# A change to a kernel

A Trainium2 kernel in Tile. Each change is traced through the code before it is run; then its result is given, and at the end why.

## The inputs

From the reference program:

~~~python
D_MODEL = 1024
BATCH = 1
SEQ = 256
DEPTH = 1
D_CONV = D_MODEL
CONV_WIDTH = 3
N_HEADS = 16
HEAD_DIM = 64
D_ATTN = N_HEADS * HEAD_DIM
ATTN_PATTERNS = ((128, 1), (512, 4), (2048, 16))
QB = 128
IN_COLS = 4 * D_CONV + 4 * D_ATTN + 2 * D_MODEL
EPS = 1e-6
DEPTH_2 = 2
N_MEM = 256
MAIN_W = 3 * D_MODEL // 4
N_HEADS_2 = MAIN_W // HEAD_DIM
MEM_HEADS = 4
MEM_W = D_MODEL - MAIN_W
MEM_HEAD_DIM = MEM_W // MEM_HEADS
MIX_W = MAIN_W + MEM_W
NSA_KV_HEADS = 1
NSA_KV_W = NSA_KV_HEADS * HEAD_DIM
CMP_LEN = 32
CMP_STRIDE = 16
CMP_HIDDEN = 4 * HEAD_DIM
SLC_BLOCK = 64
SLC_TOPK = 16
WINDOW = 512
NSA_Q_CHUNK = 64
FORCE_SCORE = 1.0e4
MOBA_BLOCK = 256
MOBA_TOPK = 3
MOBA_Q_CHUNK = 8
REL_BUCKETS = 32
REL_MAX_DIST = 128
D_FF = 2816
CONV_W = 3
N_A = DEPTH_2 // 2
N_B = DEPTH_2 - N_A
ALPHA = (2.0 * DEPTH_2) ** 0.25
BETA = (8.0 * DEPTH_2) ** -0.25
LN_EPS = 1e-5
NEG_INF = -1e30
TINY = 1e-30
A_IN = sum(A_IN_SIZES)
B_IN_SIZES = (MAIN_W, MEM_W)
B_IN = sum(B_IN_SIZES)
def setup_inputs(seed=0):
    out = dict(first_inputs(seed))
    for name, value in second_inputs(seed + 1).items():
        if name != "x":
            out[name + "_2"] = value
    return out
def setup_inputs(seed=0):
    import zlib
    import numpy as np
    out = dict(_drawn_inputs(seed))
    spreads = {}
    factors = {'norm_g': 3.77,
     'b_merge': 8.0,
     'final_g': 2.834,
     'a_cmp_pe_k_2': 8.0,
     'a_cmp_w1_k_2': 3.04,
     'a_cmp_w2_k_2': 3.168,
     'a_cmp_pe_v_2': 5.93,
     'a_w_mem_kv_2': 2.859,
     'b_w_mem_kv_2': 2.878,
     'ffn_conv_b_2': 8.0}
    for name, (base, spread) in spreads.items():
        noise = np.random.default_rng([zlib.crc32(name.encode()), seed]).standard_normal(out[name].shape)
        drawn = base * np.exp(spread * noise) if base else spread * noise
        out[name] = jnp.asarray(drawn.astype(out[name].dtype))
    for name, factor in factors.items():
        out[name] = (out[name] * factor).astype(out[name].dtype)
    return out
~~~

## The kernel

This version passes the check below. Parts that the changes do not touch are left out, as marked.

~~~python
import math
from contextlib import ExitStack, nullcontext
import numpy as np
import concourse.bass as bass
import concourse.tile as tile
from concourse import mybir
from concourse._compat import with_exitstack
F32 = mybir.dt.float32
F32R = mybir.dt.float32r
AF = mybir.ActivationFunctionType
OP = mybir.AluOpType
AX = mybir.AxisListType
S = 256
D = 1024
KD = D // 128
H1 = 16
H2 = 12
DFF = 2816
MF = DFF // 128
NCMP = 15
ALPHA = 4.0 ** 0.25
LN_EPS = 1e-5
RMS_EPS = 1e-6
NEG = -1e30
TINY = 1e-30
BIG = 3e38
GELU_C = math.sqrt(2.0 / math.pi)
KO = {"o": [0, 1, 2, 3, 4, 5, 6, 7], "a": [6, 7, 0, 1, 2, 3, 4, 5], "b": [6, 7, 0, 1, 2, 3, 4, 5]}
OUT_ORDER = [(0, 0), (2, 0), (0, 1), (2, 1), (1, 0), (1, 1), (3, 0), (3, 1)]
TOK_FIRST = (False, True)
def ffn_order(l):
    tok = TOK_FIRST[l]
    o = [("fx", 0), ("fx", 1)] if tok else []
    for m in range(MF):
        o += [("fa", m)] if m > 1 or not tok else []
        o += [("fb", m)]
        if 1 <= m < MF - 2:
            o.append(("fo", m - 1))
    return o + [("fo", m) for m in range(MF - 3, MF)]
# ... lines 40 to 67 left out
def pack(inp):
    def colw(w, c0, n=128):
        return w[:, c0:c0 + n].reshape(KD, 128, n).transpose(1, 0, 2)
    def colx(w, c0, i, ko=None):
        ko = list(range(8)) if ko is None else ko
        a = w[:, c0:c0 + 256].reshape(KD, 128, 256)
        return a[ko[4 * i:4 * i + 4]].transpose(1, 0, 2)
# ... lines 75 to 142 left out
def alibi_tiles():
    p = np.arange(128)[:, None]
    j = np.arange(256)[None, :]
    dl = 128 + p - j
    c = ((dl >= 0) & (dl <= 128)).astype(np.float64) + ((dl >= 0) & (dl % 4 == 0)) \
        + ((dl >= 0) & (dl % 16 == 0))
    slopes = np.exp2(-8.0 * np.arange(1, H1 + 1) / H1)
    out = np.empty((128, H1, 256), np.float32)
    for h in range(H1):
        b = -slopes[h] * dl + np.log(np.maximum(c, 1.0))
        out[:, h] = np.where(c > 0, b, NEG)
    return out
def bucket_onehot():
    n = np.arange(256)
    nf = np.maximum(n, 1).astype(np.float32)
    large = 16 + (np.log(nf / np.float32(16)) / np.float32(math.log(128 / 16))
                  * np.float32(16)).astype(np.int32)
    bk = np.where(n < 16, n, np.minimum(large, 31))
    oh = np.zeros((33, 384), np.float32)
    for i in range(384):
        d = 255 - i
        oh[bk[d] if d >= 0 else 32, i] = 1.0
    return oh
def feat_vecs(inp):
    g = {k: np.asarray(v) for k, v in inp.items()}
    def fm(a):
        a = a.reshape(-1, a.shape[-1] // 128, 128)
        return a.transpose(2, 1, 0).reshape(128, -1)
# ... lines 171 to 179 left out
FV_N = 504
def select_mat():
    m = np.zeros((128, 32), np.float32)
    for p in range(128):
        m[p, p % 32] = 1.0
    return m
@with_exitstack
def tile_net(ctx, tc, wpack, x, gvec, normg, fvec, alibi, onehot, relb, sel, out):
    nc = tc.nc
    PE, DVE, ACT, POOL, SP = nc.tensor, nc.vector, nc.scalar, nc.gpsimd, nc.sync
    UNITS = plan()
    RB, HB, LA = 5, 6, 9
    PRI = 600
    LOW = 64
    NWARM = 12
    const = ctx.enter_context(tc.tile_pool(name="const", bufs=1))
    wp = ctx.enter_context(tc.tile_pool(name="wp", bufs=1))
    big = ctx.enter_context(tc.tile_pool(name="big", bufs=1))
    wk = ctx.enter_context(tc.tile_pool(name="wk", bufs=3))
    ps = ctx.enter_context(tc.tile_pool(name="ps", bufs=2, space=bass.MemoryType.PSUM))
    scratch = nc.dram_tensor("rel_rows", (H2, 128, 384), F32, kind="Internal").ap()
    raw, hl = {}, {}
    st = {"dma": 0, "prep": 0, "ptr": 0, "hold": []}
    def issue_after(ins):
        return tc.issue_after(ins.ins) if ins is not None else nullcontext()
    def is_raw(i):
        return UNITS[i][0] in ("w1k", "w1v")
    def dma_to(n):
        while st["dma"] <= min(n, len(UNITS) - 1):
            i = st["dma"]
            raw[i] = wp.tile([128, 1024], F32, name="raw", tag="raw", bufs=RB)
            SP.dma_start(raw[i], wpack[i])
            st["dma"] += 1
    def at(*name):
        return UNITS.index(name)
# ... lines 215 to 219 left out
    def pair(i):
        for k in free:
            if free[k] and any(a <= i < b for a, b in spans.get(k, [(0, len(UNITS))])):
                free[k] -= 1
                kind[i] = k
                if k == "w":
                    return [wp.tile([128, 1024], F32R, name=n, tag=n, bufs=HB) for n in ("whi", "wlo")]
                t = big.tile([128, 2, 1024], F32R, name="w" + k[:2], tag=k[:2], bufs=2)
                return [t[:, 0, :], t[:, 1, :]]
# ... lines 229 to 247 left out
    def take(*name):
        i = st["ptr"]
        assert UNITS[i] == name, (UNITS[i], name)
        st["ptr"] += 1
        prep_to(i + LA)
        if is_raw(i):
            return i, raw[i]
        return i, hl[i]
    def drop(i):
        if is_raw(i):
            del raw[i]
            dma_to(i + RB)
        else:
            del hl[i]
            free[kind.pop(i)] += 1
    def view(w, kind):
        if kind == "W":
            return w.rearrange("p (k c) -> p k c", k=8)
        if kind == "X":
            return w.rearrange("p (k c) -> p k c", k=4)
        return w
    def mm_w(out_ps, w, X):
        hi, lo = view(w[0], "W"), view(w[1], "W")
        xh, xl = X
        n = 0
        for k in range(8):
            PE.matmul(out_ps, hi[:, k], xh[k], start=(k == 0), stop=False)
            PE.matmul(out_ps, lo[:, k], xh[k], start=False, stop=False)
        for k in range(8):
            PE.matmul(out_ps, hi[:, k], xl[k], start=False, stop=(k == 7))
    def mm_x(out_ps, w, X, ks, tb, start, stop):
        hi, lo = view(w[0], "X"), view(w[1], "X")
        xh, xl = X
        t = slice(128 * tb, 128 * tb + 128)
        for n, k in enumerate(ks):
            PE.matmul(out_ps, xh[k][:, t], hi[:, n], start=(start and n == 0), stop=False)
            PE.matmul(out_ps, xh[k][:, t], lo[:, n], start=False, stop=False)
        for n, k in enumerate(ks):
            PE.matmul(out_ps, xl[k][:, t], hi[:, n], start=False, stop=(stop and n == len(ks) - 1))
    def bank(tag, shape=(128, 512)):
        return ps.tile(list(shape), F32, name=tag, tag=tag, bufs=2)
    def tmp(tag, bufs=2, dt=F32, n=256):
        return wk.tile([128, n], dt, name=tag, tag=tag, bufs=bufs)
    ident = const.tile([128, 128], F32, name="ident")
# ... lines 292 to 294 left out
    fv = const.tile([128, FV_N], F32, name="fv")
    selm = const.tile([128, 32], F32, name="selm")
    ohs = wk.tile([128, 512], F32, name="P", tag="P", bufs=4)[0:33, 0:384]
    rls = const.tile([33, H2], F32, name="rls")
    mhalf = const.tile([128, 1], F32, name="mhalf")
    POOL.memset(mhalf, -0.5)
    xt = big.tile([128, 2, D], F32, name="xt")
    gb = None
    def load_gb(rows, late=False):
        t = big.tile([128, 2, D], F32, name="gb", tag="gb")
        if late:
            behind(t[:, 0, 0:1])
        for i, r in enumerate(rows):
            POOL.dma_start(t[:, i, :], bass.AP(tensor=gvec.tensor, offset=gvec.offset + r * D,
                                               ap=[[0, 128], [1, D]]))
        return t
    XT = (big.tile([128, KD, S], F32R, name="xth"), big.tile([128, KD, S], F32R, name="xtl"))
    SA = [big.tile([128, KD, S], F32R, name=n, tag="sa", bufs=2) for n in ("sah", "sal")]
    def ksl(t):
        return [t[:, k, :] for k in range(KD)]
    Xk = (ksl(XT[0]), ksl(XT[1]))
    Ak = (ksl(SA[0]), ksl(SA[1]))
    def stat(name, n=1):
        return wk.tile([128, n], F32, name=name, tag=name, bufs=4)
    bst = {}
    def chunk_stats(tb, q, h, n=1):
        if q == 0:
            bst[tb] = stat("bst", 24)
        for i in range(q, q + n):
            DVE.bn_stats(bst[tb][:, 6 * i:6 * i + 6], h[:, 256 * i:256 * i + 256])
    def rstd_of(tb, rms, eps):
        mv = stat("mv", 2)
        DVE.bn_aggr(mv, bst[tb].rearrange("p (a b) -> p a b", a=4))
        v = stat("var")
        if rms:
            DVE.scalar_tensor_tensor(v, mv[:, 0:1], mv[:, 0:1], mv[:, 1:2], op0=OP.mult, op1=OP.add)
            DVE.tensor_scalar(v, v, eps, None, op0=OP.add)
        else:
            DVE.tensor_scalar(v, mv[:, 1:2], eps, None, op0=OP.add)
        r = stat("rstd")
        pw = POOL.tensor_tensor(r, v, mhalf, OP.pow)
        return mv, r, pw
    def split_out(dst, k, src):
        ACT.activation(dst[0][:, k, :], src, AF.Copy)
        DVE.tensor_tensor(dst[1][:, k, :], src, dst[0][:, k, :].bitcast(F32), OP.subtract)
    for tb in range(2):
        for c in (slice(0, 512), slice(512, 1024)):
            SP.dma_start(xt[:, tb, c], x[128 * tb:128 * tb + 128, c])
    dma_to(RB - 1)
    ng = const.tile([128, KD], F32, name="ng")
# ... lines 345 to 347 left out
    def fill_mem(l, what):
        ids, X = [], ([], [])
        def part(i):
            n, w = take("mem", i)
            ids.append(n)
            for j in range(2):
                wv = view(w[j], "X")
                X[j].extend(wv[:, k] for k in range(4))
        part(0)
        if "k" in what:
            t = big.tile([128, 2, 256], F32, name="kmT", tag="kmT")
            kmT[l] = t
            for m in range(2):
                p = bank("mm")[:, 0:256]
                n, w = take("km%d" % l, m)
                hi, lo = view(w[0], "W"), view(w[1], "W")
                for h in range(2):
# ... lines 365 to 367 left out
                    for k in ks:
                        PE.matmul(p, hi[:, k], X[0][k], start=(k == 0), stop=False)
                        PE.matmul(p, lo[:, k], X[0][k], start=False, stop=False)
                    for k in ks:
                        PE.matmul(p, hi[:, k], X[1][k], start=False, stop=(k == 7))
                drop(n)
                ACT.activation(t[:, m, :], p, AF.Copy)
        if "v" in what:
            t = big.tile([128, 2, 256], F32, name="vmt", tag="vmt")
            vmt[l] = t
            p = [bank("mm")[:, 0:256] for _ in range(2)]
            for i in range(2):
                n, w = take("vm%d" % l, i)
                for tb in range(2):
                    mm_x(p[tb], w, X, range(4 * i, 4 * i + 4), tb, i == 0, i == 1)
                drop(n)
                if i == 0 and "k" not in what:
                    part(1)
            for tb in range(2):
                ACT.activation(t[:, tb, :], p[tb], AF.Copy)
        for i in ids:
            drop(i)
    Tq = {}
    def load_T(kind, qd):
        t = big.tile([128, 4, 256], F32, name="Tq", tag="Tq", bufs=2)
        if kind == 1:
            behind(t[:, 0, 0:1])
            POOL.dma_start(t, alibi[:, 4 * qd:4 * qd + 4, :])
        else:
            for i in range(4):
                h = 4 * qd + i
                POOL.dma_start(t[:, i, :], bass.AP(tensor=scratch.tensor,
                                                   offset=scratch.offset + h * 128 * 384 + 127,
                                                   ap=[[383, 128], [1, 256]]))
        Tq[kind, qd] = t
    def causal_item(heads, brs, T, v_of, gate, pre_pv, done, room=None):
        nb = len(brs)
        e = {}
        def s1():
            e["nm"] = stat("nm", 4 * nb).rearrange("p (t h b) -> p t h b", t=2, h=2)
            e["sm"] = stat("sm", 4 * nb).rearrange("p (t h b) -> p t h b", t=2, h=2)
            for b in range(nb):
                p = [bank("s"), bank("s")]
                for t, (c0, c1, k1) in enumerate(((0, 128, 128), (128, 384, 256))):
                    for hi, (r, q, kk, ti) in enumerate(heads):
                        PE.matmul(p[hi][:, c0:c1], q[r, 128 * t:128 * t + 128], kk[b][r, 0:k1],
                                  start=True, stop=True)
                for hi, (r, q, kk, ti) in enumerate(heads):
                    P = room[hi, b] if room else wk.tile([128, 512], F32, name="P", tag="P", bufs=4)
                    e["P", hi, b] = P
                    for tb, (c0, c1, j0) in enumerate(((0, 128, 128), (128, 384, 0))):
                        DVE.tensor_tensor_reduce(out=P[:, c0:c1], in0=p[hi][:, c0:c1], in1=T[:, ti, j0:256],
                                                 scale=-1.0, scalar=BIG, op0=OP.add, op1=OP.min,
                                                 accum_out=e["nm"][:, tb, hi, b:b + 1])
                    for tb, (c0, c1) in enumerate(((0, 128), (128, 384))):
                        ACT.activation(P[:, c0:c1], P[:, c0:c1], AF.Exp, scale=-1.0,
                                       bias=e["nm"][:, tb, hi, b:b + 1],
                                       accum_out=e["sm"][:, tb, hi, b:b + 1])
        def mid():
            sm = e["sm"]
            DVE.reciprocal(sm, sm)
            if gate is not None:
                DVE.tensor_tensor(sm, sm, gate, OP.mult)
            for hi in range(2):
                for b in range(nb):
                    P = e["P", hi, b]
                    for tb, (c0, c1) in enumerate(((0, 128), (128, 384))):
                        DVE.tensor_scalar(P[:, c0:c1], P[:, c0:c1], sm[:, tb, hi, b:b + 1], None, op0=OP.mult)
        def s2():
            for hi in range(2):
                for b in range(nb):
                    P = e.pop(("P", hi, b))
                    p = bank("pt")
                    PE.transpose(p[:, 0:128], P[:, 0:128], ident)
                    PE.transpose(p[:, 128:256], P[:, 128:256], ident)
                    PE.transpose(p[:, 256:384], P[:, 256:384], ident)
                    PT = wk.tile([128, 512], F32, name="PT", tag="PT", bufs=4)
                    e["PT", hi, b] = PT
                    if nb == 2 and b == 1 and hi == 1:
                        DVE.tensor_copy(PT[:, 0:384], p[:, 0:384])
                    else:
                        ACT.activation(PT[:, 0:384], p[:, 0:384], AF.Copy)
        def s3():
            po = bank("o")
            first = True
            if pre_pv is not None:
                pre_pv(po)
                first = False
            for b in range(nb):
                for sb, (c0, c1, t0) in enumerate(((0, 256, 0), (256, 384, 128))):
                    for hi in range(2):
                        PE.matmul(po[64 * hi:64 * hi + 64, t0:256], v_of(b, hi, sb), e["PT", hi, b][:, c0:c1],
                                  start=(first and sb == 0 and b == 0), stop=(b == nb - 1 and sb == 1),
                                  skip_group_check=True)
            done(po)
        return [s1, mid, s2, s3]
    def mem_item(l, pr, qm, done):
        e = {}
        def s1():
            e["nm"] = stat("nmm", 4).rearrange("p (h t) -> p h t", h=2)
            e["sm"] = stat("smm", 4).rearrange("p (h t) -> p h t", h=2)
            p = [bank("s"), bank("s")]
            for tb in range(2):
                for hi in range(2):
                    r = slice(64 * hi, 64 * hi + 64)
                    PE.matmul(p[hi][:, 256 * tb:256 * tb + 256], qm[r, 128 * tb:128 * tb + 128], kmT[l][r, pr, :],
                              start=True, stop=True)
            for hi in range(2):
                DVE.tensor_reduce(e["nm"][:, hi, :], p[hi].rearrange("p (t m) -> p t m", t=2), axis=AX.X,
                                  op=OP.max, negate=True)
                P = wk.tile([128, 512], F32, name="P", tag="P", bufs=4)
                e["P", hi] = P
                for tb in range(2):
                    c = slice(256 * tb, 256 * tb + 256)
                    ACT.activation(P[:, c], p[hi][:, c], AF.Exp, bias=e["nm"][:, hi, tb:tb + 1],
                                   accum_out=e["sm"][:, hi, tb:tb + 1])
        def mid():
            DVE.reciprocal(e["sm"], e["sm"])
            for hi in range(2):
                P = e["P", hi]
                for tb in range(2):
                    c = slice(256 * tb, 256 * tb + 256)
                    DVE.tensor_scalar(P[:, c], P[:, c], e["sm"][:, hi, tb:tb + 1], None, op0=OP.mult)
        def s2():
            for hi in range(2):
                P = e.pop(("P", hi))
                p = bank("pt")
                for tb in range(2):
                    for mb in range(2):
                        PE.transpose(p[:, 256 * mb + 128 * tb:256 * mb + 128 * tb + 128],
                                     P[:, 256 * tb + 128 * mb:256 * tb + 128 * mb + 128], ident)
                PT = wk.tile([128, 512], F32, name="PT", tag="PT", bufs=4)
                e["PT", hi] = PT
                ACT.activation(PT, p, AF.Copy)
        def s3():
            po = bank("o")
            for mb in range(2):
                for hi in range(2):
                    PE.matmul(po[64 * hi:64 * hi + 64, 0:256],
                              vmt[l][:, mb, 128 * pr + 64 * hi:128 * pr + 64 * hi + 64],
                              e["PT", hi][:, 256 * mb:256 * mb + 256], start=(mb == 0), stop=(mb == 1),
                              skip_group_check=True)
            done(po)
        return [s1, mid, s2, s3]
    f8 = lambda name: big.tile([128, KD, S], F32, name=name, tag="f8", bufs=2)
    wm = bank("s")
    for _ in range(NWARM):
        PE.matmul(wm[:, 0:128], ident, ident, start=True, stop=True)
    dg = []
    chunk_stats(0, 0, xt[:, 0, :], 4)
    _, r0, _ = rstd_of(0, True, RMS_EPS)
    junk = f8("junk")
    sq = [stat("sq0"), stat("sq1")]
    for half in range(2):
        ACT.activation(junk[:, 2 * half:2 * half + 2, :].rearrange("p k t -> p (k t)"),
                       xt[:, 1, 512 * half:512 * half + 512], AF.Square,
                       accum_out=sq[half])
    DVE.tensor_scalar(sq[0], sq[0], 1.0 / D, RMS_EPS, op0=OP.mult, op1=OP.add)
    DVE.scalar_tensor_tensor(sq[0], sq[1], 1.0 / D, sq[0], op0=OP.mult, op1=OP.add)
    r1 = stat("rstd")
    POOL.tensor_tensor(r1, sq[0], mhalf, OP.pow)
    for r in (r0, r1):
        dg.append(wk.tile([128, 512], F32, name="P", tag="P", bufs=4)[:, 0:128])
# ... lines 531 to 537 left out
    for ks in ((0, 2, 1, 3), (4, 5, 6, 7)):
        for tb in range(2):
            for k in ks:
                PE.matmul(pf[k][:, 128 * tb:128 * tb + 128], xt[:, tb, 128 * k:128 * k + 128], dg[tb],
                          start=True, stop=True)
        for k in ks:
            xh = ACT.activation(XT[0][:, k, :], pf[k], AF.Copy, scale=ng[:, k:k + 1])
            xl = DVE.scalar_tensor_tensor(XT[1][:, k, :], pf[k], ng[:, k:k + 1], XT[0][:, k, :].bitcast(F32),
                                          op0=OP.mult, op1=OP.subtract)
    st["hold"] = [(xh, xl)] * 5
    def behind(t):
        DVE.tensor_copy(t, XT[1][0:t.shape[0], 7, 255:256].bitcast(F32))
# ... lines 550 to 557 left out
    v1 = big.tile([128, 2, D], F32, name="v1", tag="v")
    def proj_tok(name, c, dst_fn, first=False):
        i0, a = take(name, c, 0)
        i1, b = take(name, c, 1)
# ... lines 562 to 572 left out
        for tb in range(2):
# ... lines 574 to 586 left out
    rrow = const.tile([H2, 384], F32, name="rrow")
    ACT.activation(rrow, p33[0:H2, 0:384], AF.Copy)
    POOL.dma_start(scratch, rrow[:, None, :].to_broadcast([H2, 128, 384]))
    def feat(name, X):
        i, w = take(*name)
        p = bank("mm")
        mm_w(p[:, 0:256], w, X)
        drop(i)
        return p[:, 0:256]
# ... lines 596 to 600 left out
    def mk1(j):
        T = Tq[1, j // 2]
        heads = [(slice(64 * i, 64 * i + 64), qt[j], [kt[j]], 2 * (j % 2) + i) for i in range(2)]
        def done(po):
            ACT.activation(o1[:, j, :], po[:, 0:256], AF.Copy)
        it = causal_item(heads, [0], T,
# ... lines 607 to 610 left out
            def s1b():
                f()
                load_T(1, j // 2 + 2)
            it[0] = s1b
        return it
    class Seq:
        def __init__(self):
            self.q, self.c = [], []
        def add(self, it):
            self.q.append(it)
        def mid(self):
            if self.c and len(self.c) == 3:
                self.c.pop(0)()
        def post(self):
            if not self.c:
                if not self.q:
                    return
                self.c = list(self.q.pop(0))
            self.c.pop(0)()
        def busy(self):
            return bool(self.q or self.c)
    sq = Seq()
    def copy_scaled(name, src, scale):
        t = wk.tile([128, 256], F32, name=name, tag="qk", bufs=8)
        ACT.activation(t, src, AF.Copy, scale=scale)
        return t
# ... lines 637 to 646 left out
    def late():
        while att and (1, att[0] // 2) in Tq:
            sq.add(mk1(att.pop(0)))
    cw = fv[:, FV_CW:FV_CW + 24].rearrange("p (k w) -> p k w", w=3)
    def conv_taps(c, src, w0, w1):
        DVE.scalar_tensor_tensor(c[:, 1:256], src[:, 0:255], w1, c[:, 1:256], op0=OP.mult, op1=OP.add)
        DVE.scalar_tensor_tensor(c[:, 2:256], src[:, 0:254], w0, c[:, 2:256], op0=OP.mult, op1=OP.add)
# ... lines 654 to 666 left out
        ACT.activation(c, cx, AF.Copy, scale=cw[:, j, 2:3])
# ... lines 668 to 679 left out
    def silu_mul(name, j, other):
        p = feat((name, j), Xk)
        sg = tmp("t1")
        ACT.activation(sg, p, AF.Sigmoid)
        t = tmp("t2")
        DVE.tensor_tensor(t, sg, other[:, j, :], OP.mult)
        f = tmp("t3")
        DVE.tensor_tensor(f, t, p, OP.mult)
        split_out(SA, j, f)
# ... lines 689 to 700 left out
    for j in range(8):
        p = feat(("gc", j), Xk)
        sg = tmp("t1")
        ACT.activation(sg, p, AF.Sigmoid, bias=fv[:, FV_BM + j:FV_BM + j + 1])
# ... lines 705 to 707 left out
        ACT.activation(sg, p, AF.Sigmoid, bias=fv[:, FV_BM + 8 + j:FV_BM + 9 + j])
# ... lines 709 to 711 left out
        split_out(SA, j, t)
    def residual(tb, c0, acc, alpha):
        n = acc.shape[1]
        c = slice(c0, c0 + n)
        i = DVE.scalar_tensor_tensor(xt[:, tb, c], xt[:, tb, c], alpha, acc, op0=OP.mult, op1=OP.add)
        chunk_stats(tb, c0 // 256, xt[:, tb, :], n // 256)
        return i
    def final_norm(acc, *rest):
        def send(tb, c):
            (ACT, SP)[tb].dma_start(out[128 * tb:128 * tb + 128, c], xt[:, tb, c])
        halves = (slice(0, 512), slice(512, 1024))
        with tc.high_priority(offset=PRI):
            residual(0, 0, acc[0, 0], ALPHA)
            residual(0, 512, acc[0, 1], ALPHA)
            mv, r, _ = rstd_of(0, False, LN_EPS)
            nm = stat("nmr")
            rs = residual(1, 0, acc[1, 0], ALPHA)
            with issue_after(rs):
                DVE.scalar_tensor_tensor(nm, mv[:, 0:1], -1.0, r, op0=OP.mult, op1=OP.mult)
            c = halves[1]
            DVE.scalar_tensor_tensor(xt[:, 1, c], xt[:, 1, c], ALPHA, acc[1, 1], op0=OP.mult, op1=OP.add)
            for q, p in zip((2, 3), rest):
                c = slice(256 * q, 256 * q + 256)
                DVE.tensor_tensor(xt[:, 1, c], xt[:, 1, c], p[:, 0:256], OP.add)
                chunk_stats(1, q, xt[:, 1, :])
            mv, r1, pw = rstd_of(1, False, LN_EPS)
            for c in halves:
                DVE.scalar_tensor_tensor(xt[:, 1, c], xt[:, 1, c], mv[:, 0:1], gb[:, 0, c],
                                         op0=OP.subtract, op1=OP.mult)
            for c in halves:
                DVE.scalar_tensor_tensor(xt[:, 1, c], xt[:, 1, c], r1, gb[:, 1, c], op0=OP.mult, op1=OP.add)
                send(1, c)
            for i, c in enumerate(halves):
                y = xt[:, 0, c]
                ACT.activation(y, y, AF.Identity, bias=nm, scale=r)
                with issue_after(pw if i else None):
                    POOL.tensor_tensor(y, y, gb[:, 0, c], OP.mult)
                if i == 0:
                    POOL.tensor_tensor(y, y, gb[:, 1, c], OP.add)
                    send(0, c)
            for e, c in ((POOL, slice(512, 768)), (DVE, slice(768, 1024))):
                e.tensor_tensor(xt[:, 0, c], xt[:, 0, c], gb[:, 1, c], OP.add)
            send(0, halves[1])
    def norm_all(acc, alpha, rms, eps):
        def apply(tb, mv, r, q, aside):
            c = slice(256 * q, 256 * q + 256)
            y, g0, g1 = xt[:, tb, c], gb[:, 0, c], gb[:, 1, c]
            if aside:
                nm = 0.0
                if not rms:
                    nm = stat("nmr")
                    DVE.scalar_tensor_tensor(nm, mv[:, 0:1], -1.0, r, op0=OP.mult, op1=OP.mult)
                ACT.activation(y, y, AF.Copy if rms else AF.Identity, bias=nm, scale=r)
                POOL.tensor_tensor(y, y, g0, OP.mult)
                if not rms:
                    DVE.tensor_tensor(y, y, g1, OP.add)
            elif rms:
                DVE.scalar_tensor_tensor(y, y, r, g0, op0=OP.mult, op1=OP.mult)
            else:
                DVE.scalar_tensor_tensor(y, y, mv[:, 0:1], g0, op0=OP.subtract, op1=OP.mult)
                DVE.scalar_tensor_tensor(y, y, r, g1, op0=OP.mult, op1=OP.add)
        def to_feat(tb, q):
            p = bank("o")
            for i in range(2):
                k = 2 * q + i
                PE.transpose(p[:, 128 * i:128 * i + 128], xt[:, tb, 128 * k:128 * k + 128], ident)
            pv = p[:, 0:256].rearrange("p (k t) -> p k t", k=2)
            t = slice(128 * tb, 128 * tb + 128)
            xh = ACT.activation(XT[0][:, 2 * q:2 * q + 2, t], pv, AF.Copy)
            xl = DVE.tensor_tensor(XT[1][:, 2 * q:2 * q + 2, t], pv, XT[0][:, 2 * q:2 * q + 2, t].bitcast(F32),
                                   OP.subtract)
            st["xt"] = xh, xl
        def put(tb, mv, r, qs, aside, feats):
            for q in qs:
                apply(tb, mv, r, q, q in aside)
            for q in qs:
                if q in feats:
                    to_feat(tb, q)
        with tc.high_priority(offset=PRI):
            for c0, p in acc[0]:
                residual(0, c0, p, alpha)
            mv, r, _ = rstd_of(0, rms, eps)
            residual(1, *acc[1][0], alpha)
            put(0, mv, r, (0, 1, 2, 3), (2, 3), (0, 1))
            for c0, p in acc[1][1:]:
                residual(1, c0, p, alpha)
        for q in (2, 3):
            to_feat(0, q)
# ... lines 800 to 802 left out
    def out_gemm(name, key, X, alpha, rms, eps, filler, hooks=()):
        ko = KO[key]
        hooks = list(hooks)
        half0 = [bank("mm") for _ in range(2)]
        c2 = [bank("s") for _ in range(2)]
        c3 = [None, None]
        def reg(tb, c):
            if c < 2:
                return half0[tb][:, 256 * c:256 * c + 256]
            if c == 3 and c3[tb] is None:
                c3[tb] = bank("pt")
            return (c2 if c == 2 else c3)[tb][:, 0:256]
        for c, i in OUT_ORDER[:4]:
            n, w = take(name, c, i)
            for tb in range(2):
                mm_x(reg(tb, c), w, X, ko[4 * i:4 * i + 4], tb, i == 0, i == 1)
            drop(n)
            if hooks:
                hooks.pop(0)()
        un = [take(name, c, i) for c, i in OUT_ORDER[4:]]
        def tail(c, tb):
            for i in range(2):
                mm_x(reg(tb, c), un[(c // 2) * 2 + i][1], X, ko[4 * i:4 * i + 4], tb, i == 0, i == 1)
        tail(1, 0)
        tail(3, 0)
        tail(1, 1)
        tail(3, 1)
        for n, _ in un:
            drop(n)
        norm_all([[(0, half0[tb]), (512, c2[tb][:, 0:256]), (768, c3[tb][:, 0:256])] for tb in range(2)],
                 alpha, rms, eps)
        free_now, held = {"wo": (0, 4), "wa": (2, 4), "wb": (0, 7)}[name]
        st["hold"] = [(None, None)] * free_now + [st["xt"]] * held
        if filler:
            filler()
    gb = load_gb([0], True)
    out_gemm("wo", "o", Ak, 1.0, True, RMS_EPS, lambda: fill_mem(0, "kv"))
    gb = load_gb([1, 2])
    for qd in range(2):
        load_T(2, qd)
    kc2 = big.tile([128, 2, 256], F32, name="kc2")
    ksw = big.tile([128, 2, 256], F32, name="ksw")
    blk = big.tile([128, 2, 16, 32], F32, name="blk", tag="f8", bufs=2)
    kcbd = const.tile([128, 64], F32, name="kcbd")
    vcb = const.tile([128, 2, 128], F32, name="vcb")
    POOL.memset(blk, 0.0)
    POOL.memset(kc2[64:128, :, 255:256], 0.0)
    POOL.memset(kcbd, 0.0)
    POOL.memset(vcb, 0.0)
    p = feat(("kcvc",), Xk)
    for i in range(2):
        r = slice(64 * i, 64 * i + 64)
        ACT.activation(kc2[0:64, i, :], p[r, :], AF.Copy)
        DVE.tensor_copy(kc2[64:128, i, 0:255], p[r, 1:256])
    for i in range(2):
        pe = fv[:, FV_PE + 16 * i:FV_PE + 16 * i + 16]
        kv = kc2[:, i, :].rearrange("p (n r) -> p n r", r=16)
        for a in range(2):
            DVE.tensor_tensor(blk[:, i, 8 * a:8 * a + 8, 0:NCMP],
                              kv[:, a:a + NCMP, 0:16:2].rearrange("p n j -> p j n"),
                              pe[:, 8 * a:8 * a + 8, None].to_broadcast([128, 8, NCMP]), OP.add)
    p = feat(("kskw",), Xk)
    for i in range(2):
        r = slice(64 * i, 64 * i + 64)
        ACT.activation(ksw[0:64, i, :], p[r, :], AF.Copy)
        DVE.tensor_copy(ksw[64:128, i, :], p[r, :])
    cps = {}
    def compress_part(i, part):
        nm = "w1k" if i == 0 else "w1v"
        if part == 0:
            cps[i] = bank("o")
        for u in (2 * part, 2 * part + 1):
            n, w = take(nm, u)
            wv = view(w, "X")
            for c in range(4):
                PE.matmul(cps[i][32 * c:32 * c + 32, 0:256], blk[:, i, 4 * u + c, :], wv[:, c],
                          start=(u == 0), stop=(u == 3), skip_group_check=True,
                          tile_position=(0, 32 * c))
            drop(n)
    hs = {}
    def compress_h(i):
        hs[i] = tmp("hs")
        ACT.activation(hs[i], cps[i][:, 0:256], AF.Copy)
    ht = {}
    def compress_g(i):
        q = bank("pt")
        for m in range(2):
            PE.matmul(q[:, 32 * m:32 * m + 32], hs[i][:, 128 * m:128 * m + 128], selm, start=True, stop=True)
        u = q[:, 0:64]
        a = tmp("cg1", n=64)
        ACT.activation(a, u, AF.Square)
        DVE.tensor_scalar(a, a, 0.044715, 1.0, op0=OP.mult, op1=OP.add)
        DVE.tensor_tensor(a, a, u, OP.mult)
        ACT.activation(a, a, AF.Tanh, scale=GELU_C)
        b = tmp("cg2", n=64)
        DVE.scalar_tensor_tensor(b, a, 1.0, u, op0=OP.add, op1=OP.mult)
        DVE.tensor_scalar(b, b, 0.5, None, op0=OP.mult)
        ht[i] = b.rearrange("p (m n) -> p m n", m=2)
    def compress_o(i):
        w2 = fv[:, FV_W2 + 128 * i:FV_W2 + 128 * i + 128].rearrange("p (m d) -> p m d", m=2)
        q = bank("pt")
        if i == 0:
            for m in range(2):
                PE.matmul(q[0:64, 0:32], w2[:, m, :], ht[i][:, m, :], start=(m == 0), stop=(m == 1))
            ACT.activation(kcbd[0:64, 0:NCMP], q[0:64, 0:NCMP], AF.Copy)
            DVE.tensor_copy(kcbd[64:128, 32:32 + NCMP], q[0:64, 0:NCMP])
        else:
            for m in range(2):
                PE.matmul(q[0:32, 0:64], ht[i][:, m, :], w2[:, m, :], start=(m == 0), stop=(m == 1))
            for n in range(4):
                f = ACT.activation if n % 2 == 0 else None
                d = vcb[32 * n:32 * n + NCMP, n // 2, 64 * (n % 2):64 * (n % 2) + 64]
                if f:
                    ACT.activation(d, q[0:NCMP, 0:64], AF.Copy)
                else:
                    DVE.tensor_copy(d, q[0:NCMP, 0:64])
    va = big.tile([128, 2, 128], F32, name="va", tag="va")
    G = const.tile([128, 2, 36], F32, name="G")
    Gv = G.rearrange("p t (h b) -> p t h b", b=3)
    qa = {}
    def q_tile(name, j, d, key):
        p = feat((name, j), Xk)
        sq2_mid()
        d[key] = wk.tile([128, 256], F32, name="qa", tag="qk", bufs=8)
        ACT.activation(d[key], p, AF.Copy, scale=0.125)
    PTc = {}
    def cmp_item(qd):
        e = {}
        T = Tq[2, qd]
        def s1():
            bc = wk.tile([128, 2, 4, 32], F32, name="bc", tag="bc", bufs=1)
            POOL.memset(bc, NEG)
            POOL.tensor_copy(bc[:, 0, :, 0:7], T[:, :, 159:256:16])
            POOL.tensor_copy(bc[:, 1, :, 0:NCMP], T[:, :, 31:256:16])
            p = bank("s")
            for tb in range(2):
                for i in range(2):
                    PE.matmul(p[:, 128 * tb + 64 * i:128 * tb + 64 * i + 64],
                              qa[2 * qd + i][:, 128 * tb:128 * tb + 128], kcbd, start=True, stop=True)
            P = wk.tile([128, 512], F32, name="P", tag="P", bufs=4)
            e["P"] = P
            Pv = P[:, 0:256].rearrange("p (g n) -> p g n", n=32)
            DVE.tensor_tensor(Pv, p[:, 0:256].rearrange("p (g n) -> p g n", n=32),
                              bc.rearrange("p t h n -> p (t h) n"), OP.add)
            m = stat("cm", 8)
            DVE.tensor_reduce(m, Pv, axis=AX.X, op=OP.max)
            DVE.tensor_scalar(m, m, 0.5 * NEG, None, op0=OP.max)
            DVE.tensor_tensor(Pv, Pv, m[:, :, None].to_broadcast([128, 8, 32]), OP.subtract)
            ACT.activation(P[:, 0:256], P[:, 0:256], AF.Exp)
        def mid():
            Pv = e["P"][:, 0:256].rearrange("p (g n) -> p g n", n=32)
            d = stat("cd", 8)
            DVE.tensor_reduce(d, Pv, axis=AX.X, op=OP.add)
            DVE.tensor_scalar(d, d, TINY, None, op0=OP.max)
            DVE.reciprocal(d, d)
            DVE.tensor_tensor(d.rearrange("p (t h) -> p t h", t=2), d.rearrange("p (t h) -> p t h", t=2),
                              Gv[:, :, 4 * qd:4 * qd + 4, 0], OP.mult)
            DVE.tensor_tensor(Pv, Pv, d[:, :, None].to_broadcast([128, 8, 32]), OP.mult)
        def s2():
            p = bank("pt")
            for tb in range(2):
                PE.transpose(p[:, 128 * tb:128 * tb + 128], e["P"][:, 128 * tb:128 * tb + 128], ident)
            PTc[qd] = wk.tile([128, 256], F32, name="PTc", tag="PTc", bufs=2)
            ACT.activation(PTc[qd], p[:, 0:256], AF.Copy)
        return [s1, mid, s2, lambda: None]
    pmore = big.tile([128, 4, 512], F32, name="pmore", tag="f8", bufs=2)
    def mkA(j):
        heads = [(slice(64 * i, 64 * i + 64), qa[j], [ksw[:, 0, :], ksw[:, 1, :]], 2 * (j % 2) + i)
                 for i in range(2)]
        def pre(po):
            PE.matmul(po[:, 0:256], vcb[:, j % 2, :], PTc[j // 2], start=True, stop=False,
                      skip_group_check=True)
        def done(po):
            split_out(SA, j, po[:, 0:256])
        return causal_item(heads, [0, 1], Tq[2, j // 2],
                           lambda b, hi, sb: va[:, sb, 64 * b:64 * b + 64],
                           Gv[:, :, 2 * j:2 * j + 2, 1:3], pre, done,
                           {(hi, b): pmore[:, 2 * hi + b, :] for hi in range(2) for b in range(2)} if j % 2 else None)
    class Pipe:
        def __init__(self):
            self.f = []
        def mid(self):
            for it in self.f:
                if len(it) == 3:
                    it.pop(0)()
        def post(self, new=None):
            for it in self.f:
                it.pop(0)()
            if new is not None:
                it = list(new)
                it.pop(0)()
                self.f.append(it)
            self.f = [it for it in self.f if it]
    pp = Pipe()
    def sq2_mid():
        pp.mid()
    q_tile("qma", 0, qa, 6)
    compress_part(0, 0)
    pp.post(mem_item(0, 0, qa[6], lambda po: split_out(SA, 6, po[:, 0:256])))
    q_tile("qma", 1, qa, 7)
    compress_part(0, 1)
    compress_h(0)
    pp.post(mem_item(0, 1, qa[7], lambda po: split_out(SA, 7, po[:, 0:256])))
    pp.mid()
    i0, a = take("vg", 0)
    i1, b = take("vg", 1)
    p = bank("mm")
    for tb in range(2):
        o = p[:, 256 * tb:256 * tb + 256]
        mm_x(o, a, Xk, [0, 1, 2, 3], tb, True, False)
        mm_x(o, b, Xk, [4, 5, 6, 7], tb, False, True)
    drop(i0)
    drop(i1)
    pv = p.rearrange("p (a b) -> p a b", a=2)
    ACT.activation(va, pv[:, :, 0:128], AF.Copy)
    ACT.activation(G, pv[:, :, 128:164], AF.Exp, scale=-1.0)
    DVE.tensor_scalar(G, G, 1.0, None, op0=OP.add)
    DVE.reciprocal(G, G)
    pp.post()
    compress_g(0)
    compress_part(1, 0)
    q_tile("qa", 0, qa, 0)
    pp.post()
    compress_part(1, 1)
    compress_h(1)
    compress_o(0)
    q_tile("qa", 1, qa, 1)
    compress_g(1)
    pp.post(cmp_item(0))
    q_tile("qa", 2, qa, 2)
    compress_o(1)
    pp.post(mkA(0))
    q_tile("qa", 3, qa, 3)
    pp.post(mkA(1))
    load_T(2, 2)
    q_tile("qa", 4, qa, 4)
    pp.post(cmp_item(1))
    pp.mid()
    pp.post(mkA(2))
    q_tile("qa", 5, qa, 5)
    pp.post(mkA(3))
    pp.mid()
# ... lines 1045 to 1052 left out
    pp.post()
    out_gemm("wa", "a", Ak, ALPHA, False, LN_EPS, lambda: fill_mem(1, "k"))
    def ffn(l, filler, last):
        b0 = FV_F + 88 * l
# ... lines 1057 to 1059 left out
        for tb in range(2):
            for half in range(2):
                acc[tb, half] = bank("s" if tb == 0 else "pt")
        gg = {}
        def first_two():
            us = [take("fx%d" % l, i) for i in range(2)]
            y = wk.tile([128, 512], F32, name="P", tag="P", bufs=4)
            po = [bank("mm") for _ in range(2)]
            for tb in range(2):
                for i in range(2):
                    mm_x(po[tb][:, 0:256], us[i][1], Xk, range(4 * i, 4 * i + 4), tb, i == 0, i == 1)
                ACT.activation(y[:, 256 * tb:256 * tb + 256], po[tb][:, 0:256], AF.Copy)
            for i, _ in us:
                drop(i)
            return y
        def ab(m):
            if m < 2 and TOK_FIRST[l]:
                p = bank("o")
                for tb in range(2):
                    PE.transpose(p[:, 128 * tb:128 * tb + 128],
                                 y[:, 256 * tb + 128 * m:256 * tb + 128 * m + 128], ident)
            else:
                p = bank("mm")
                i, w = take("fa%d" % l, m)
                mm_w(p[:, 0:256], w, Xk)
                drop(i)
            c = tmp("t1")
            ACT.activation(c, p[:, 0:256], AF.Identity, bias=cbf[:, m:m + 1], scale=cwf[:, m, 2:3])
            conv_taps(c, p[:, 0:256], cwf[:, m, 0:1], cwf[:, m, 1:2])
            i, w = take("fb%d" % l, m)
            pb = bank("mm" if m < 2 and TOK_FIRST[l] else "o")[:, 0:256]
            mm_w(pb, w, Xk)
            drop(i)
            ge = tmp("t2")
            ACT.activation(ge, c, AF.Gelu_apprx_tanh)
            f = tmp("t3")
            DVE.tensor_tensor(f, ge, pb, OP.mult)
            gh = wk.tile([128, 256], F32R, name="gh", tag="gh", bufs=3)
            gl = wk.tile([128, 256], F32R, name="gl", tag="gl", bufs=3)
            ACT.activation(gh, f, AF.Copy)
            DVE.tensor_tensor(gl, f, gh.bitcast(F32), OP.subtract)
            gg[m] = (gh, gl)
        def od(w, m, tb, c0, dst, start, stop):
            hi, lo = w
            t = slice(128 * tb, 128 * tb + 128)
            gh, gl = gg[m]
            c = slice(c0, c0 + dst.shape[1])
            PE.matmul(dst, gh[:, t], hi[:, c], start=start, stop=False)
            PE.matmul(dst, gh[:, t], lo[:, c], start=False, stop=False)
            PE.matmul(dst, gl[:, t], hi[:, c], start=False, stop=stop)
# ... lines 1110 to 1126 left out
        for tb, c0, dst, fr in ends:
# ... lines 1128 to 1142 left out
    TB = {0: Tq[2, 0]}
    load_T(2, 1)
    TB[1] = Tq[2, 1]
    SA = [big.tile([128, KD, S], F32R, name=n, tag="sa", bufs=2) for n in ("sah", "sal")]
    Ak = (ksl(SA[0]), ksl(SA[1]))
    vb = big.tile([128, 2, 768], F32, name="vb", tag="v")
# ... lines 1149 to 1154 left out
    def mkB(j):
        heads = [(slice(64 * i, 64 * i + 64), qt[j], [kt[j]], 2 * (j % 2) + i) for i in range(2)]
        return causal_item(heads, [0], TB[j // 2],
                           lambda b, hi, sb: vb[:, sb, 128 * j + 64 * hi:128 * j + 64 * hi + 64],
                           None, None, lambda po: split_out(SA, j, po[:, 0:256]))
# ... lines 1160 to 1179 left out
    def hk():
        pp.mid()
        pp.post()
# ... lines 1183 to 1186 left out
def kernel(**inputs):
# ... lines 1188 to 1205 left out
    args = [nc.dram_tensor(k, a.shape, mybir.dt.from_np(a.dtype), kind="ExternalInput").ap()
            for k, a in arrays.items()]
    o = nc.dram_tensor("out", (S, D), F32, kind="ExternalOutput").ap()
# ... lines 1209 to 1213 left out
~~~

## The check

Each version is built for the chip and then run in the instruction-level simulator with its race detector on. The run must end, and the outputs must be finite and agree with the reference within bounds. A version can fail by a data race, a semaphore race, a deadlock, NaN or inf, wrong values, a read of memory that it has not written, or a refusal by the build. The simulator fills memory that was never written with NaN and refuses most reads of bytes that still belong to an earlier tile. Tile gives a tile its slot at its first write; tiles of one tag take their slots in the order in which the code first writes them, while other ready work may be reordered; a deadlock over slots is found when the kernel is built.

## Change 1, to the kernel above

~~~diff
--- before.py
+++ after.py
@@ -400,29 +400,46 @@
                                                    offset=scratch.offset + h * 128 * 384 + 127,
                                                    ap=[[383, 128], [1, 256]]))
         Tq[kind, qd] = t
-    def causal_item(heads, brs, T, v_of, gate, pre_pv, done, room=None):
+    def scores_plain(heads, nb):
+        for b in range(nb):
+            p = [bank("s"), bank("s")]
+            for t, (c0, c1, k1) in enumerate(((0, 128, 128), (128, 384, 256))):
+                for hi, (r, q, kk, ti) in enumerate(heads):
+                    PE.matmul(p[hi][:, c0:c1], q[r, 128 * t:128 * t + 128], kk[b][r, 0:k1],
+                              start=True, stop=True)
+            for hi in range(2):
+                yield hi, b, 0, p[hi][:, 0:128]
+                yield hi, b, 1, p[hi][:, 128:384]
+    def scores_split(heads, nb):
+        def mm(dst, r, q, t, n):
+            PE.matmul(dst, q[:, 128 * t:128 * t + 128], ksh[:, :, 0:n], start=True, stop=False)
+            PE.matmul(dst, q[r, 128 * t:128 * t + 128], kwl[r, :, 0:n], start=False, stop=True)
+        p = bank("s")
+        for hi, (r, q, kk, ti) in enumerate(heads):
+            mm(p[:, 256 * hi:256 * hi + 256], r, q, 0, 128)
+        for hi in range(2):
+            for b in range(2):
+                yield hi, b, 0, p[:, 256 * hi + 128 * b:256 * hi + 128 * b + 128]
+        for hi, (r, q, kk, ti) in enumerate(heads):
+            p = bank("s")
+            mm(p, r, q, 1, 256)
+            for b in range(2):
+                yield hi, b, 1, p[:, 256 * b:256 * b + 256]
+    def causal_item(heads, brs, T, v_of, gate, pre_pv, done, room=None, scores=scores_plain):
         nb = len(brs)
         e = {}
         def s1():
             e["nm"] = stat("nm", 4 * nb).rearrange("p (t h b) -> p t h b", t=2, h=2)
             e["sm"] = stat("sm", 4 * nb).rearrange("p (t h b) -> p t h b", t=2, h=2)
-            for b in range(nb):
-                p = [bank("s"), bank("s")]
-                for t, (c0, c1, k1) in enumerate(((0, 128, 128), (128, 384, 256))):
-                    for hi, (r, q, kk, ti) in enumerate(heads):
-                        PE.matmul(p[hi][:, c0:c1], q[r, 128 * t:128 * t + 128], kk[b][r, 0:k1],
-                                  start=True, stop=True)
-                for hi, (r, q, kk, ti) in enumerate(heads):
-                    P = room[hi, b] if room else wk.tile([128, 512], F32, name="P", tag="P", bufs=4)
-                    e["P", hi, b] = P
-                    for tb, (c0, c1, j0) in enumerate(((0, 128, 128), (128, 384, 0))):
-                        DVE.tensor_tensor_reduce(out=P[:, c0:c1], in0=p[hi][:, c0:c1], in1=T[:, ti, j0:256],
-                                                 scale=-1.0, scalar=BIG, op0=OP.add, op1=OP.min,
-                                                 accum_out=e["nm"][:, tb, hi, b:b + 1])
-                    for tb, (c0, c1) in enumerate(((0, 128), (128, 384))):
-                        ACT.activation(P[:, c0:c1], P[:, c0:c1], AF.Exp, scale=-1.0,
-                                       bias=e["nm"][:, tb, hi, b:b + 1],
-                                       accum_out=e["sm"][:, tb, hi, b:b + 1])
+            for hi, b, tb, src in scores(heads, nb):
+                if tb == 0:
+                    e["P", hi, b] = room[hi, b] if room else wk.tile([128, 512], F32, name="P", tag="P", bufs=4)
+                c0, c1, j0 = ((0, 128, 128), (128, 384, 0))[tb]
+                P = e["P", hi, b][:, c0:c1]
+                nm = e["nm"][:, tb, hi, b:b + 1]
+                DVE.tensor_tensor_reduce(out=P, in0=src, in1=T[:, heads[hi][3], j0:256], scale=-1.0, scalar=BIG,
+                                         op0=OP.add, op1=OP.min, accum_out=nm)
+                ACT.activation(P, P, AF.Exp, scale=-1.0, bias=nm, accum_out=e["sm"][:, tb, hi, b:b + 1])
         def mid():
             sm = e["sm"]
             DVE.reciprocal(sm, sm)
@@ -841,7 +858,8 @@
     for qd in range(2):
         load_T(2, qd)
     kc2 = big.tile([128, 2, 256], F32, name="kc2")
-    ksw = big.tile([128, 2, 256], F32, name="ksw")
+    ksh = big.tile([128, 2, 256], F32R, name="ksh")
+    kwl = wk.tile([128, 2, 256], F32R, name="kwl", tag="kwl", bufs=1)
     blk = big.tile([128, 2, 16, 32], F32, name="blk", tag="f8", bufs=2)
     kcbd = const.tile([128, 64], F32, name="kcbd")
     vcb = const.tile([128, 2, 128], F32, name="vcb")
@@ -864,8 +882,10 @@
     p = feat(("kskw",), Xk)
     for i in range(2):
         r = slice(64 * i, 64 * i + 64)
-        ACT.activation(ksw[0:64, i, :], p[r, :], AF.Copy)
-        DVE.tensor_copy(ksw[64:128, i, :], p[r, :])
+        for o in (slice(0, 64), slice(64, 128)):
+            ACT.activation(ksh[o, i, :], p[r, :], AF.Copy)
+        for o in (slice(0, 64), slice(64, 128)):
+            DVE.tensor_tensor(kwl[o, i, :], p[r, :], ksh[r, i, :].bitcast(F32), OP.subtract)
     cps = {}
     def compress_part(i, part):
         nm = "w1k" if i == 0 else "w1v"
@@ -881,7 +901,7 @@
             drop(n)
     hs = {}
     def compress_h(i):
-        hs[i] = tmp("hs")
+        hs[i] = tmp("hs", 1)
         ACT.activation(hs[i], cps[i][:, 0:256], AF.Copy)
     ht = {}
     def compress_g(i):
@@ -919,12 +939,20 @@
     va = big.tile([128, 2, 128], F32, name="va", tag="va")
     G = const.tile([128, 2, 36], F32, name="G")
     Gv = G.rearrange("p t (h b) -> p t h b", b=3)
-    qa = {}
+    qa, qs = {}, {}
     def q_tile(name, j, d, key):
         p = feat((name, j), Xk)
         sq2_mid()
         d[key] = wk.tile([128, 256], F32, name="qa", tag="qk", bufs=8)
         ACT.activation(d[key], p, AF.Copy, scale=0.125)
+        if name == "qa":
+            for i in range(2):
+                r, o = slice(64 * i, 64 * i + 64), slice(64 - 64 * i, 128 - 64 * i)
+                t = "gh" if i == 0 else "gl"
+                qs[j, i] = wk.tile([128, 256], F32R, name="qs", tag=t, bufs=3)
+                ACT.activation(qs[j, i][r, :], p[r, :], AF.Copy, scale=0.125)
+                DVE.scalar_tensor_tensor(qs[j, i][o, :], p[r, :], 0.125, qs[j, i][r, :].bitcast(F32),
+                                         op0=OP.mult, op1=OP.subtract)
     PTc = {}
     def cmp_item(qd):
         e = {}
@@ -967,7 +995,7 @@
         return [s1, mid, s2, lambda: None]
     pmore = big.tile([128, 4, 512], F32, name="pmore", tag="f8", bufs=2)
     def mkA(j):
-        heads = [(slice(64 * i, 64 * i + 64), qa[j], [ksw[:, 0, :], ksw[:, 1, :]], 2 * (j % 2) + i)
+        heads = [(slice(64 * i, 64 * i + 64), qs[j, i], None, 2 * (j % 2) + i)
                  for i in range(2)]
         def pre(po):
             PE.matmul(po[:, 0:256], vcb[:, j % 2, :], PTc[j // 2], start=True, stop=False,
@@ -977,7 +1005,8 @@
         return causal_item(heads, [0, 1], Tq[2, j // 2],
                            lambda b, hi, sb: va[:, sb, 64 * b:64 * b + 64],
                            Gv[:, :, 2 * j:2 * j + 2, 1:3], pre, done,
-                           {(hi, b): pmore[:, 2 * hi + b, :] for hi in range(2) for b in range(2)} if j % 2 else None)
+                           {(hi, b): pmore[:, 2 * hi + b, :] for hi in range(2) for b in range(2)} if j % 2 else None,
+                           scores_split)
     class Pipe:
         def __init__(self):
             self.f = []
~~~

### Trace

1. Hunks in order.
- Hunk 1: adds generators `scores_plain` and `scores_split`; `s1` of `causal_item` consumes them. Touches PSUM tag `s` (bufs 2), tag `P` (bufs 4), `nm`, `sm`, `ksh`, `kwl`.
- Hunk 2: `ksw` (F32) becomes `ksh` (F32R, big) plus `kwl` (F32R, wk, bufs 1), each [128, 2, 256].
- Hunk 3: fills `ksh` on ACT and `kwl` on DVE from PSUM `p`.
- Hunk 4: `hs` goes from bufs 2 to 1.
- Hunk 5: new `qs[j, i]`, F32R [128, 256], tags `gh` and `gl`, bufs 3.
- Hunks 6 and 7: `mkA` uses `qs` and `scores_split`.

2. `scores_plain`. The matmuls, column ranges and `j0` are unchanged. `heads[hi][3]` is `ti`. The order is now TTR, Exp, TTR, Exp per block, and each Exp reads only its own `nm`. With nb = 1 this takes two `s` banks, as before, so `mk1` and `mkB` compute the same values.

3. Is the arithmetic of `scores_split` right? For head i, `qs[j,i][r]` = hi(q/8) and `qs[j,i][o]` = q/8 − hi. For i = 0, r = 0:64 and o = 64:128; for i = 1 they swap. `ksh[o, i, :]` holds hi(k_i) in both partition halves, and `kwl` holds lo(k_i) in both halves. The first matmul contracts 128 partitions and gives (qhi + qlo)·khi. The second contracts rows `r` and gives qhi·klo. Only lo·lo is dropped, the same term `mm_w` drops. Index 1 of `ksh` is the branch b, as it was in `ksw[:, b, :]`.

4. Do shapes and columns line up? For tb 0, the moving operand `ksh[:, :, 0:128]` is 2×128 = 256 columns into `p[:, 256*hi:256*hi+256]`, and b lands at 256·hi + 128·b: 0, 128, 256, 384. The mask is `T[:, ti, 128:256]`, 128 wide. For tb 1, `ksh[:, :, 0:256]` is 512 columns, exactly one bank, b at 256·b, with mask `T[:, ti, 0:256]`. All yields match their `P` slices.

5. Do the written-bits survive? Bank one gets hi 0 start, hi 0 stop, hi 1 start, hi 1 stop. The second start clears bits only after group 0 is closed, and the data stays.

6. Two row tiles into one bank? The tb 0 bank gets four writes: K = 128 at partition 0, then K = 64 at partition 0 (`r` = 0:64, columns 0:256), then K = 128, then K = 64 at partition 64 (columns 256:512). The Trainium skill, "PSUM — Partial Sum Buffer", says different row tiles of one tiling mode may not write one bank together. The old code kept the heads in `p[0]` and `p[1]`. The two 64-row tiles now share a bank. Between them stands a full 128-row matmul, which overlaps both row groups. Matmuls start and end in program order. Per-subarray concurrency exists only between disjoint row groups, so the full matmul separates the two half tiles on the array. The tb 1 banks pair a full tile with one half tile. Whether the race detector counts full-against-half or the non-adjacent pair as a conflict is not stated in the Trainium skill. This remains a possible B.

7. Slots of `s`. `scores_split` takes three banks on two slots. The third bank (hi 1, tb 1) needs one of the first two released; in code order the first is the tb 0 bank. Its readers are four TTRs, each needing a first write of `P`. For odd j the room is `pmore`. For even j, four `P` tiles are needed.
- `pp.post(mkA(0))` runs cmp_item(0).s2 first, since its mid ran in `q_tile("qa",2)`, so that `P` is releasable. The mem items finished s2 earlier.
- `mkA(2)`: `pp.mid()` precedes it, then cmp_item(1).s2. mkA(0).s2 ran at `post(mkA(1))`.
All four slots are free through earlier-issued work. The old code also held four `P` tiles at once.

8. Slots of `gh` and `gl`, three each. Writes come in the order j = 0, 1, 2 (slots full), then `post(mkA(0))` reads qs[0], then j = 3 needs qs[0] released. Its last readers are the s1 matmuls of mkA(0), issued earlier. Then `post(mkA(1))`, and j = 4 reuses the slot of qs[1]. mkA(2) precedes j = 5, and mkA(3) follows it. Live at the end: 3, 4, 5. Each new write waits only on earlier code. Lines 1045 to 1052 are left out. FFN `gh` and `gl` tiles have the same shape and bufs and come after `out_gemm("wa")`.

9. `hs` with one buffer. `compress_h(0)` writes it, `compress_g(0)` reads it by matmul, and `compress_h(1)` comes later in the code than `compress_g(0)`. The slot is released in time.

10. Who writes before the first read? In the `ksh` loop, i = 0 writes both halves of `ksh[:, 0]` and then reads `ksh[0:64, 0]`. i = 1 writes both halves and then reads `ksh[64:128, 1]`. `kwl` is covered for both o and both i. Each `qs` gets `r` from ACT and `o` from DVE, together all 128 partitions and 256 columns. `qa[j]` is still written for `cmp_item`.

11. Are the operands legal? The new DVE ops have one PSUM input `p[r]` and one SBUF input starting at the same partition `r`, so the two-SBUF-quadrant hang in the Trainium skill, "VectorE: DVE Perf Modes", does not apply. Partition-shifted outputs appear in `DVE.tensor_copy(kc2[64:128, ...], p[r, ...])` and `ACT.activation(kc2[0:64, i, :], p[r, :])`. A 0 to 64 shift on ACT is new, with a legal start partition. Both matmul operands are F32R, with the stationary and moving operands starting at the same `r`, 128 stationary columns, and the output at partition 0. Producers write F32R directly, as `split_out` does. The new forms are a 3-D moving operand (`ksh[:, :, 0:128]`, strided, into a 2-D dst) and a K = 64 F32R matmul at partition 64. Whether the builder accepts them is not visible. Element counts agree, 256 and 512. ACT and DVE readers of `p` share a tile, and Tile serialises them.

12. Space. `ksh` replaces `ksw` at 2048 B. `kwl` adds 2048 B and `hs` frees 1024 B. `qs` reuses existing tags. The net is +1024 B per partition. The total cannot be formed because several allocations are left out. Shrinking `hs` and borrowing `gh` and `gl` suggest a tight budget that was fitted on purpose.

13. Weighing. No fault is certain on the printed lines: values, coverage and slot order all close. The riskiest new access is the pair of 64-row matmuls in the shared tb 0 bank, which the full-array `PE.matmul(dst, q[:, ...], ksh[:, :, 0:n], start=True, stop=False)` of head 1 separates. Next come a builder refusal of the strided or half-height F32R operand, and the extra 1 KiB. The forecast is a pass, with H and B as the remaining risks.

Verdict before the run: it passes the check (chance of passing: 62 in 100).

### Result

The version failed with a data race.

~~~text
PsumBankConflict: PSUM bank conflict (core 0): PE WRITE(s_5022) and the earlier PE WRITE(s_5022) both use PSUM bank 1, partitions 0-31, and nothing orders them: the earlier instruction is PE instruction #3041 and engine PE is only synchronized with PE instructions through #3009. PSUM collision: two Tensor Engine matmuls from different row tiles (stationary operands at SBUF partitions 0 and 64, tiling mode 64x128) write the same PSUM bank quadrant (partitions 0-127 and 0-127) without ordering. The PE array runs different row tiles of one tiling mode concurrently; on trn2 this is NRT error 1004 (PSUM_COLLISION) at 4 or more fp32 columns per matmul and silently wrong sums at 1-2 columns.
Prior Instruction I-5024 :  PE Matmult out=[dt.float32@s_5022_set:[[512, 128], [1, 256]]] in=[dt.float32r@kwl_4455_set:[[512, 64], [256, 2], [1, 128]], dt.float32r@qs_4867_set:[[256, 64], [1, 128]]] start_tensor_calc=False stop_tensor_calc=True tile_size=(64, 128) tile_position=(0, 0) 
Current Instruction I-5026 :  PE Matmult out=[dt.float32@s_5022_set+256:[[512, 128], [1, 256]]] in=[dt.float32r@kwl_4455_set+32768:[[512, 64], [256, 2], [1, 128]], dt.float32r@qs_4870_set+16384:[[256, 64], [1, 128]]] start_tensor_calc=False stop_tensor_calc=True tile_size=(64, 128) tile_position=(64, 0)  update:S[PE_49]+=4
~~~

## Trying a fix

Step 6 names this pair: I-5024 and I-5026 are the `kwl` matmuls of heads 0 and 1, from partitions 0 and 64 into the halves of `s_5022`. The race detector does not take the full matmul between them as ordering them. Contracting all 128 rows removes both row tiles.

~~~diff
--- before.py
+++ after.py
@@ -414,5 +414,5 @@
         def mm(dst, r, q, t, n):
             PE.matmul(dst, q[:, 128 * t:128 * t + 128], ksh[:, :, 0:n], start=True, stop=False)
-            PE.matmul(dst, q[r, 128 * t:128 * t + 128], kwl[r, :, 0:n], start=False, stop=True)
+            PE.matmul(dst, q[:, 128 * t:128 * t + 128], kwl[:, :, 0:n], start=False, stop=True)
         p = bank("s")
         for hi, (r, q, kk, ti) in enumerate(heads):
~~~

Both matmuls of `mm` now use all 128 rows, so no row tiles share a bank. `kwl` holds the low part of k in both halves, and `qs` holds the high and low parts of q, so the sum gains the low-by-low term. No tile or slot is added. The build already accepted space and operands; a later race or a value error hidden by the early stop is the remaining risk. A pass is likely. Chance of passing: 88 in 100.

The patched version passed the check.

The run confirms that full-height operands clear the conflict on `s_5022`; the patched version was not run on a chip. The patch cures the fault, since no 64-row write into that shared bank is left. It gives up the 64-row contraction in `mm`, gains the low-by-low term, and keeps the bank packing of the change. The printed code shows no other place to mend.

## Why change 1 failed

The message and the PSUM page that step 6 cites give the rule: different row tiles of one tiling mode may not write one bank quadrant at the same time, disjoint columns or not, and software must order them. TensorE instructions get queue order only. Before the change, `p = [bank("s"), bank("s")]` protected the 64-row matmuls, one tile per head.

On a chip this pair colliding gives status 1004 at 256 columns. Whether the intervening full matmul keeps them apart on silicon was not run.

The trace in hindsight. Step 6 found the exact pair: "The two 64-row tiles now share a bank." It then argued the pair away: "the full matmul separates the two half tiles on the array." That treats starting and ending in program order as non-overlap. It also rests on "Per-subarray concurrency exists only between disjoint row groups", a limit that is stated for weight loads against running matmuls. The Trainium skill, "TensorE: Matmul & The Clock Gate", gives the program order and also shows matmuls overlapping in time: the drain of one overlaps the fill of the next. Step 6 left the pair as a possible failure, yet step 13 called it the riskiest new access, relied on the separation and forecast a pass. The printed code showed no wait between the two `kwl[r, :, 0:n]` matmuls and a lost one-bank-per-head split, which called for a forecast of a data race.

The run settles what step 11 left open about the strided moving operand and the 64-row F32R matmul: both were built and appear in the message. Step 11 was wrong that "A 0 to 64 shift on ACT is new": `compress_o` at n = 2 already copies `q[0:NCMP, 0:64]` on ACT into `vcb` from partition 64. This did not bear on the failure.

To carry over. When a change packs outputs of matmuls from different row tiles of one tiling mode (here 64-row operands at partitions 0 and 64) into the same quadrant of one PSUM bank, count the pair as unordered even with another matmul between them. Separate tiles, a real wait or an explicit drain between the two, or full-height operands cure it.
